# A change to a kernel

A Trainium2 kernel in raw Bass. Each change is traced through the code before it is run; then its result is given, and at the end why.

## The inputs

From the reference program:

~~~python
D_MODEL = 1024
BATCH = 1
SEQ = 512
DEPTH = 1
DEC_BATCH = 8
DEC_SEQ = 4
PAST_LEN = 2048
PAGE_SIZE = 128
N_META = 16
MIX_WIDTH = D_MODEL
ATT_DIM = 64
ATT_WIDTH = MIX_WIDTH // 2
ATT_HEADS = ATT_WIDTH // ATT_DIM
IDX_HEADS = 8
IDX_DIM = 64
TOPK_MAX = 256
RET_DK = 128
RET_DV = 128
RET_WIDTH = MIX_WIDTH - ATT_WIDTH
RET_HEADS = RET_WIDTH // RET_DV
CHUNK = 128
Q_BLOCK = 128
D_FF = 2816
ROPE_BASE = 10000.0
LN_EPS = 1e-5
GN_EPS = 1e-5
ALPHA = (2.0 * DEPTH) ** 0.25
BETA = (8.0 * DEPTH) ** -0.25
IN_SPLITS = (ATT_WIDTH, ATT_WIDTH, ATT_WIDTH, IDX_HEADS * IDX_DIM, IDX_DIM, IDX_HEADS,
             RET_HEADS * RET_DK, RET_HEADS * RET_DK, RET_WIDTH, RET_WIDTH)
IN_COLS = sum(IN_SPLITS)
kernel_name = "hymba_dsa_retention_macaron_step"
_drawn_inputs = setup_inputs
def setup_inputs(seed: int = 0) -> dict:
    key = jax.random.key(seed)
    ks = jax.random.split(key, 24)
    f32 = jnp.float32
    n_pages = PAST_LEN // PAGE_SIZE
    n_used = DEC_BATCH * n_pages
    n_pool = n_used + max(1, n_used // 4)
    def nrm(k, shape, scale):
        return jax.random.normal(k, shape, f32) * scale
    page_table = jax.random.permutation(ks[6], n_pool)[:n_used].reshape(DEC_BATCH, n_pages).astype(jnp.int32)
    return {
        "x_prompt": nrm(ks[0], (BATCH, SEQ, D_MODEL), 1.0),
        "x_sample": nrm(ks[1], (DEC_BATCH, DEC_SEQ, D_MODEL), 1.0),
        "cache_k": nrm(ks[2], (DEPTH, n_pool, PAGE_SIZE, ATT_HEADS, ATT_DIM), 1.0),
        "cache_v": nrm(ks[3], (DEPTH, n_pool, PAGE_SIZE, ATT_HEADS, ATT_DIM), 1.0),
        "cache_idx_k": nrm(ks[4], (DEPTH, n_pool, PAGE_SIZE, IDX_DIM), 1.0),
        "state_ret": nrm(ks[5], (DEPTH, DEC_BATCH, RET_HEADS, RET_DK, RET_DV), 0.5),
        "page_table": page_table,
        "meta_tokens": nrm(ks[7], (N_META, D_MODEL), 1.0),
        "ffn1_w_gate": nrm(ks[8], (DEPTH, D_MODEL, D_FF), D_MODEL ** -0.5),
        "ffn1_w_up": nrm(ks[9], (DEPTH, D_MODEL, D_FF), D_MODEL ** -0.5),
        "ffn1_w_down": nrm(ks[10], (DEPTH, D_FF, D_MODEL), BETA * D_FF ** -0.5),
        "ln1_g": 1.0 + nrm(ks[11], (DEPTH, D_MODEL), 0.02),
        "ln1_b": nrm(ks[12], (DEPTH, D_MODEL), 0.02),
        "w_in": nrm(ks[13], (DEPTH, D_MODEL, IN_COLS), D_MODEL ** -0.5),
        "w_out": nrm(ks[14], (DEPTH, MIX_WIDTH, D_MODEL), BETA * MIX_WIDTH ** -0.5),
        "ln2_g": 1.0 + nrm(ks[15], (DEPTH, D_MODEL), 0.02),
        "ln2_b": nrm(ks[16], (DEPTH, D_MODEL), 0.02),
        "ffn2_w_gate": nrm(ks[17], (DEPTH, D_MODEL, D_FF), D_MODEL ** -0.5),
        "ffn2_w_up": nrm(ks[18], (DEPTH, D_MODEL, D_FF), D_MODEL ** -0.5),
        "ffn2_w_down": nrm(ks[19], (DEPTH, D_FF, D_MODEL), BETA * D_FF ** -0.5),
        "ln3_g": 1.0 + nrm(ks[20], (DEPTH, D_MODEL), 0.02),
        "ln3_b": nrm(ks[21], (DEPTH, D_MODEL), 0.02),
    }
def setup_inputs(seed=0):
    import zlib
    import numpy as np
    out = dict(_drawn_inputs(seed))
    spreads = {}
    factors = {'ln2_g': 2.83, 'ln2_b': 2.817, 'ln3_g': 2.952, 'ln3_b': 2.748}
    for name, (base, spread) in spreads.items():
        noise = np.random.default_rng([zlib.crc32(name.encode()), seed]).standard_normal(out[name].shape)
        drawn = base * np.exp(spread * noise) if base else spread * noise
        out[name] = __import__('jax').numpy.asarray(drawn.astype(out[name].dtype))
    for name, factor in factors.items():
        out[name] = (out[name] * factor).astype(out[name].dtype)
    return out
~~~

## The kernel

This version passes the check below. Parts that the changes do not touch are left out, as marked.

~~~python
from contextlib import ExitStack, contextmanager
import numpy as np
import concourse.bass as bass
from concourse import mybir
ALU = mybir.AluOpType
ACT = mybir.ActivationFunctionType
AX = mybir.AxisListType
F32 = mybir.dt.float32
F32R = mybir.dt.float32r
I32 = mybir.dt.int32
P = 128
D, SEQ, META, DFF = 1024, 512, 16, 2816
NB, NQ, PAST, PAGE = 8, 4, 2048, 128
NPAGE = PAST // PAGE
NS = NB * NQ
TAIL = SEQ + META - 512
T = 512 + NS + TAIL
HALF = T // 2
SMP, TL = 512, 512 + NS
KT, FT = D // P, DFF // P
AH, AD, RH = 8, 64, 4
TOPK_P, TOPK_S = 128, 256
ALPHA = 2.0 ** 0.25
EPS = 1e-5
QI, KW, Q, K, V, RQ, RK, RV, G, ZT = 0, 4, 5, 9, 13, 17, 21, 25, 29, 33
FIRST = 9
NEVER, TAKEN = -1e30, -3e38
KEYS = PAST + NQ
CUT = [0, 5, 10, NPAGE]
CH, NCH = KEYS // 6, 6
LGW = (NPAGE + 1) * 32
ACC_AT = [None, 0, 256, 640, 1152]
ACC_W = 1680
CONSTS = {}
# ... lines 35 to 40 left out
CONST_W = _at
@contextmanager
def loop(eng, count, steps):
    start = [(t, t.n, k) for t, k in steps]
    with eng.Fori(0, count) as i:
        for t, n, k in start:
            t.n = i * k + n
        yield i
    for t, n, k in start:
        t.n = n + count * k
class Tally:
    def __init__(self, sem, n=0):
        self.sem, self.n = sem, n
    def up(self, k=1):
        self.n = self.n + k
        return self.n
def build(nc, x_t, wg1, wu1, wd1, wg2, wu2, wd2, w_in, w_out, k_pool, v_pool, i_pool, state, pages,
          consts, rope_tab, ret_tab, acc_tab, y_o, k_o, v_o, i_o, rp_o, rs_o):
    wgs, wus, wds = [wg1, wg2], [wu1, wu2], [wd1, wd2]
    with ExitStack() as ctx:
        def sb(name, cols, dt=F32):
            return ctx.enter_context(nc.sbuf_tensor(name, [P, cols], dt))
        sems = {}
        def sem(name):
            if name not in sems:
                sems[name] = ctx.enter_context(nc.semaphore(name))
            return sems[name]
        xbuf = sb("xbuf", KT * T)
        rbuf_at = nc.sbuf_base
        rbuf, big = sb("rbuf", KT * T), sb("big", ZT * T)
        wring, dring = sb("wring", 4 * 1024), sb("dring", 2 * FT * P)
        lg_at = nc.sbuf_base
        lg, sc, mxb = sb("lg", NB * LGW), sb("sc", KEYS), sb("mxb", 512)
        assert KT * T + 2048 <= NB * LGW + KEYS + 512
        acc = sb("acc", ACC_W)
        scr_at = nc.sbuf_base
        scr = sb("scr", 4144)
        cst = sb("cst", CONST_W)
        wi_t, wsel, qibd, qbd = sb("wi_t", 40), sb("wsel", 64), sb("qibd", 256), sb("qbd", 256)
        mask_t, small = sb("mask_t", LGW), sb("small", 160)
        def over(name, cols, offset):
            return nc.alloc_sbuf_tensor_at(name, [P, cols], F32R, offset=offset)
        x_high, x_low = over("x_high", KT * T, rbuf_at), over("x_low", KT * T, lg_at)
        w_high, w_low = over("w_high", 2048, scr_at + 2 * T * 4), over("w_low", 2048, lg_at + KT * T * 4)
        pt = ctx.enter_context(nc.sbuf_tensor("pt", [1, NB * NPAGE], I32))
        ps = ctx.enter_context(nc.psum_tensor("ps", [P, 8, 512], F32))
        def c(name):
            a, w = CONSTS[name]
            return cst[:, a:a + w]
        def tiles(buf, n, at=0):
            return buf[:, at:at + n * T].rearrange("p (k t) -> p k t", t=T)
        x, r0, z = tiles(xbuf, KT), tiles(rbuf, KT), tiles(big, ZT)
        h, rbig, mix = tiles(big, FT), tiles(big, KT), r0
        rs = [r0, rbig, r0]
        def halves(ap):
            return ap.rearrange("p (a n) -> p a n", a=2)
        def pair(p):
            return ps[:, 2 * p:2 * p + 2, 0:HALF]
        ident, ones = c("ident"), c("ones")
        lng = c("ln").rearrange("p (n k) -> p n k", n=6)
        xh, xl = tiles(x_high, KT), tiles(x_low, KT)
        wh, wl = (w[:, :].rearrange("p (s n) -> p s n", s=2) for w in (w_high, w_low))
        w4 = wring[:, :].rearrange("p (s n) -> p s n", s=4)
        d2 = dring[:, :].rearrange("p (s n) -> p s n", s=2)
        kv = dring[:, 0:4096].rearrange("p (s n) -> p s n", s=8)
        st = dring[:, 4096:5632].rearrange("p (s n) -> p s n", s=3)
        s_buf = tiles(scr, 2)
        y_buf = tiles(scr, 2, 2 * T)
        sq = tiles(scr, 2, 4 * T)
        rstd = scr[:, 6 * T:7 * T]
        kid = scr[:, 0:T]
# ... lines 112 to 134 left out
        def acc_ap(t):
            w = 128 * (t + 1) if t < 4 else 528
            return acc[0:(P if t < 4 else TAIL), ACC_AT[t]:ACC_AT[t] + w]
        block = ctx.enter_context(nc.Block())
        def page_reg(eng, at):
            return eng.value_load(pt[0:1, bass.ds(at, 1)], min_val=0, max_val=k_pool.shape[0] - 1)
        def index_pages(eng, pr):
            if pr >= 2:
                eng.wait_ge(sem("x_done"), KT)
            for b2 in range(2):
                with eng.Fori(0, NPAGE // 4) as i:
                    for j in range(4):
                        pg = page_reg(eng, i * 4 + (2 * pr + b2) * NPAGE + j)
                        eng.dma_start(kis[pr // 2][64 * b2:64 * b2 + 64, pr % 2, bass.ds(i * (4 * PAGE) + j * PAGE, PAGE)],
                                      i_pool[bass.ds(pg, 1)].rearrange("a p n -> (a p) n")) \
                            .then_inc(sem(f"ki_in{pr}"), 16)
        @block.sync
        def _(sp):
            free = [Tally(sem(f"w_free{s}")) for s in range(4)]
            sp.dma_start(pt[:, :], pages).then_inc(sem("pages_in"), 16)
            def weight(s, src, first=False):
                if not first:
                    sp.wait_ge(free[s].sem, free[s].up())
                sp.dma_start(w4[:, s, :], src).then_inc(sem(f"w_in{s}"), 16)
            def ffn_loads(m):
                for s in range(4):
                    f, up = divmod(s, 2)
                    weight(s, (wus if up else wgs)[m][f], first=(m == 0))
                with loop(sp, FT // 2 - 1, [(f, 1) for f in free]) as i:
                    for s in range(4):
                        f, up = divmod(s, 2)
                        weight(s, (wus if up else wgs)[m][bass.ds(i * 2 + 2 + f, 1)].rearrange("a p n -> (a p) n"))
                dfree = [Tally(sem(f"d_free{s}"), 4 * m) for s in range(2)]
                if m == 1:
                    for s in range(8):
                        sp.wait_ge(sem(f"kv_free{s}"), 4 * NB)
                    sp.wait_ge(sem("st_out0"), 48)
                    sp.wait_ge(sem("st_out1"), 48)
                    sp.wait_ge(sem("st_out2"), 32)
                for s in range(2):
                    sp.dma_start(d2[:, s, :], wds[m][s]).then_inc(sem(f"d_in{s}"), 16)
                with loop(sp, KT // 2 - 1, [(d, 1) for d in dfree]) as i:
                    for s in range(2):
                        sp.wait_ge(dfree[s].sem, dfree[s].up())
                        sp.dma_start(d2[:, s, :], wds[m][bass.ds(i * 2 + 2 + s, 1)].rearrange("a p n -> (a p) n")) \
                            .then_inc(sem(f"d_in{s}"), 16)
            ffn_loads(0)
            sp.wait_ge(sem("pages_in"), 16)
            for t in range(FIRST):
                weight(t % 4, w_in[t])
                if t == 3:
                    index_pages(sp, 3)
            for s in range(2):
                sp.wait_ge(sem(f"d_free{s}"), 4)
            kvf = [Tally(sem(f"kv_free{s}")) for s in range(8)]
            def kv_page(s, at, pool, first=False):
                if not first:
                    sp.wait_ge(kvf[s].sem, kvf[s].up())
                pg = page_reg(sp, at)
                sp.dma_start(kv[:, s, :], pool[bass.ds(pg, 1)].rearrange("a p n -> (a p) n")) \
                    .then_inc(sem(f"kv_in{s}"), 16)
# ... lines 196 to 206 left out
            sp.wait_ge(sem("z_done"), ZT)
            sp.dma_start(k_o, z[:, K:K + 4, :]).then_inc(sem("kvi_out"), 16)
            sp.dma_start(v_o, z[:, V:V + 4, :]).then_inc(sem("kvi_out"), 16)
            sp.dma_start(i_o, z[0:64, KW, :]).then_inc(sem("kvi_out"), 16)
# ... lines 211 to 223 left out
            sp.wait_ge(sem("y_out"), 16 * KT)
            sp.wait_ge(sem("kvi_out"), 48)
            sp.wait_ge(sem("rp_out"), 16)
            for s in range(3):
                sp.wait_ge(sem(f"st_out{s}"), 16 * ((NB - s + 2) // 3))
        @block.tensor
        def _(pe):
            w_in_t = [Tally(sem(f"w_in{s}")) for s in range(4)]
            d_in_t = [Tally(sem(f"d_in{s}")) for s in range(2)]
            kv_in_t = [Tally(sem(f"kv_in{s}")) for s in range(8)]
            hdone, rdone = Tally(sem("h_done")), Tally(sem("r_done"))
            zdone = Tally(sem("z_done"))
            pe.sem_inc(sem("sq_free"), 2)
            def mm(out, lhs, rhs, start=True, stop=True, **kw):
                return nc.tensor.matmul(out, lhs, rhs, start=start, stop=stop, **kw)
            def tr(out, in_, k0, k1):
                return nc.tensor.transpose(out, in_, ident[k0:k1, k0:k1])
            def wide(p, wt, kn, src):
                for a in range(2):
                    for k in range(kn):
                        last = mm(ps[:, 2 * p + a, 0:HALF], wt[:, k * P:(k + 1) * P],
                                  src[:, k, a * HALF:(a + 1) * HALF], k == 0, k == kn - 1)
                return last
            def weight(s):
                pe.wait_ge(w_in_t[s].sem, w_in_t[s].up(16))
            def wide_split(p, s):
                for a in range(2):
                    for k in range(KT):
                        for j, (w_, x_) in enumerate(((wh, xh), (wh, xl), (wl, xh))):
                            last = mm(ps[:, 2 * p + a, 0:HALF], w_[:, s, k * P:(k + 1) * P],
                                      x_[:, k, a * HALF:(a + 1) * HALF], k + j == 0, k == KT - 1 and j == 2)
                return last
            def ffn(m):
                hdone.n = FT * m
                pe.wait_ge(sem("xl_done"), KT * (m + 1))
                wl_done = Tally(sem("wl_done"), 2 * FT * m)
                for w in w_in_t:
                    w.up(16 * FT // 2)
                with loop(pe, FT // 2, [(wl_done, 4), (hdone, 2)]):
                    for j in range(2):
                        pe.wait_ge(sem("h_done"), hdone.up())
                        for up in range(2):
                            pe.wait_ge(sem("wl_done"), wl_done.up())
                            wide_split(2 * up + j, up).then_inc(sem(f"w_free{2 * j + up}"), 1)
                pe.wait_ge(sem("h_done"), 2 + FT * (m + 1))
                rdone.n = KT * 2 * m
                with loop(pe, KT // 2, [(w, 16) for w in d_in_t] + [(rdone, 2)]):
                    for j in range(2):
                        pe.wait_ge(sem("r_done"), rdone.up())
                        pe.wait_ge(d_in_t[j].sem, d_in_t[j].up(16))
                        wide(j, d2[:, j, :], FT, h).then_inc(sem(f"d_free{j}"), 1)
                norm(2 * m)
            def norm(n):
                r = rs[n]
                for d in range(KT):
                    pe.wait_ge(sem("r_done"), 2 + KT * n + d + 1)
                    for a in range(2):
                        last = mm(ps[:, 4 + a, 0:HALF], c("mean"), r[:, d, a * HALF:(a + 1) * HALF],
                                  d == 0, d == KT - 1)
                last.then_inc(sem("mean_full"), 1)
                for d in range(KT):
                    pe.wait_ge(sem("sq_done"), KT * n + d + 1)
                    for a in range(2):
                        last = mm(ps[:, 6 + a, 0:HALF], c("mean"), sq[:, d % 2, a * HALF:(a + 1) * HALF],
                                  d == 0, d == KT - 1)
                    last.then_inc(sem("sq_free"), 1)
                pe.wait_ge(sem("x_done"), KT * (n + 1))
# ... lines 291 to 293 left out
            def first_tile(t):
                weight(t % 4)
                if t >= 2:
                    pe.wait_ge(sem("z_done"), t - 1)
                wide(t % 2, w4[:, t % 4, :], KT, x).then_inc(sem(f"w_free{t % 4}"), 1)
            for t in range(Q):
                first_tile(t)
            pe.wait_ge(sem("z_done"), Q)
# ... lines 302 to 324 left out
            pe.wait_ge(sem("z_done"), FIRST)
# ... lines 326 to 355 left out
                    pe.wait_ge(sem("z_done"), zdone.up())
# ... lines 357 to 366 left out
            pe.wait_ge(sem("z_done"), ZT)
# ... lines 368 to 405 left out
            def ret_in(cn, t0, n):
                for hd in range(RH):
                    last = mm(ps[0:n, 0, hd * P:hd * P + n], z[:, RK + hd, t0:t0 + n], z[:, RQ + hd, t0:t0 + n])
                last.then_inc(sem("inner_full"), 1)
                for hd in range(RH):
                    last = tr(ps[0:n, 1, hd * P:(hd + 1) * P], z[:, RK + hd, t0:t0 + n], 0, P)
                last.then_inc(sem("kt_full"), 1)
            def ret_out(cn, n):
                pe.wait_ge(sem("rn_done"), cn + 1)
                for hd in range(RH):
                    last = tr(ps[:, 4, hd * P:hd * P + n], rn_b[0:n, hd * P:(hd + 1) * P], 0, n)
                last.then_inc(sem("rt_full"), 1)
# ... lines 418 to 509 left out
            def sample_turn(g):
                pe.wait_ge(sem("so_att"), g + 1)
                if g:
                    pe.wait_ge(sem("so_done"), 2 * g)
                tr(ps[0:64, 5, 0:P] if g else ps[0:64, 3, 0:P], kz_b[:, 64 * g:64 * g + 64], 0, P) \
                    .then_inc(sem("so_turned"), 1)
# ... lines 516 to 535 left out
                pe.wait_ge(sem("r_done"), KT + d + 1)
# ... lines 537 to 540 left out
        def _(act):
# ... lines 542 to 545 left out
            act.wait_ge(sem("cst_in"), 16)
            def ev(out, in_, func=ACT.Copy, **kw):
                return nc.scalar.activation(out, in_, func, **kw)
            def weight_high(s):
                act.wait_ge(w_in_t[s].sem, w_in_t[s].up(16))
                ev(wh[:, s % 2, :], w4[:, s, :]).then_inc(sem("wh_done"), 1)
            def ffn(m):
                frees = [Tally(sem(f"w_free{s}"), seen[m][s]) for s in range(4)]
                def tile(j, more):
                    for up in range(2):
                        f = frees[2 * j + up]
                        act.wait_ge(f.sem, f.up())
                        if more:
                            weight_high(2 * (1 - j) + up)
                    ev(halves(s_buf[:, j, :]), pair(j), ACT.Silu).then_inc(sem("s_done"), 1)
                with loop(act, FT // 2 - 1, [(f, 1) for f in frees] + [(w, 16) for w in w_in_t]):
                    tile(0, True)
                    tile(1, True)
                tile(0, True)
                tile(1, False)
                dn = [Tally(sem(f"d_free{j}"), 4 * m) for j in range(2)]
                with loop(act, KT // 2, [(d_, 1) for d_ in dn]):
                    for j in range(2):
                        act.wait_ge(dn[j].sem, dn[j].up())
                        ev(halves(y_buf[:, j, :]), pair(j), scale=0.5).then_inc(sem("y_done"), 1)
                norm(2 * m)
            def norm(n):
                r = rs[n]
                cd, sf = Tally(sem("c_done"), KT * n), Tally(sem("sq_free"), KT * n)
                with loop(act, KT // 2, [(cd, 2), (sf, 2)]) as i:
                    for j in range(2):
                        act.wait_ge(cd.sem, cd.up())
                        act.wait_ge(sf.sem, sf.up())
                        ev(sq[:, j, :], r[:, bass.ds(i * 2 + j, 1), :].rearrange("p a n -> p (a n)"), ACT.Square) \
                            .then_inc(sem("sq_done"), 1)
                act.wait_ge(sem("sq_free"), 2 + KT * (n + 1))
                ev(halves(rstd), pair(3), ACT.Sqrt, bias=c("eps")).then_inc(sem("std_done"), 1)
                if n == 1:
                    weight_high(0)
                    weight_high(1)
                nd = Tally(sem("n_done"), KT * n)
                with loop(act, KT, [(nd, 1)]) as i:
                    act.wait_ge(nd.sem, nd.up())
                    if n == 1:
                        ev(xh[:, bass.ds(i, 1), :].rearrange("p a n -> p (a n)"),
                           r[:, bass.ds(i, 1), :].rearrange("p a n -> p (a n)"), ACT.Identity,
                           scale=lng[:, 2, bass.ds(i, 1)], bias=lng[:, 3, bass.ds(i, 1)])
                    ev(x[:, bass.ds(i, 1), :].rearrange("p a n -> p (a n)"),
                       r[:, bass.ds(i, 1), :].rearrange("p a n -> p (a n)"), ACT.Identity,
                       scale=lng[:, 2 * n, bass.ds(i, 1)], bias=lng[:, 2 * n + 1, bass.ds(i, 1)]) \
                        .then_inc(sem("x_done"), 1)
            seen = [[0] * 4, [OUT_W[s] + 2 for s in range(4)]]
            w_in_t = [Tally(sem(f"w_in{s}")) for s in range(4)]
            act.wait_ge(sem("x_in"), 16)
            weight_high(0)
            for k in range(KT):
                ev(xh[:, k, :], x[:, k, :]).then_inc(sem("xh_done"), 1)
            weight_high(1)
            ffn(0)
            def first_tile(t):
                act.wait_ge(sem(f"w_free{t % 4}"), 11 + t // 4 + 1)
                if t == KW:
                    for lo in (0, 64):
                        ev(halves(kid[lo:lo + 64, :]), ps[0:64, 2 * (t % 2):2 * (t % 2) + 2, 0:HALF]) \
                            .then_inc(sem("kid_done"), 1)
                ev(halves(z[:, t, :]), pair(t % 2)).then_inc(sem("z_done"), 1)
            for t in range(Q):
                first_tile(t)
# ... lines 614 to 630 left out
            for g in range(2):
# ... lines 632 to 637 left out
                if g == 0:
                    for ch in range(NCH):
                        act.wait_ge(sem("sw_full"), ch + 1)
                        ev(sc[0:NS, ch * CH:(ch + 1) * CH], ps[0:NS, 6 + ch % 2, 0:CH]).then_inc(sem("sw_g0"), 1)
            wf = [Tally(sem("w_free0"), 14), Tally(sem("w_free1"), 13), Tally(sem("w_free2"), 13)]
            kf = Tally(sem("kv_free7"))
            with loop(act, NB, [(w, 1) for w in wf] + [(kf, 2)]) as i:
                for j in range(3):
                    act.wait_ge(wf[j].sem, wf[j].up())
                    ev(halves(z[:, bass.ds(i * 3 + FIRST + j, 1), :].rearrange("p a n -> p (a n)")), pair(j)) \
                        .then_inc(sem("z_done"), 1)
# ... lines 649 to 667 left out
                act.wait_ge(sem("z_done"), ZT)
# ... lines 669 to 678 left out
            def probs(u, hd, t):
                p, n, w = u % 2, (P if t < 4 else TAIL), (128 * (t + 1) if t < 4 else 528)
                act.wait_ge(sem("nmx_done"), u + 1)
                ev(l_b[0:n, p, 0:w], l_b[0:n, p, 0:w], ACT.Exp, bias=nmx[0:n, p:p + 1],
                   accum_out=ssum[0:n, p:p + 1]).then_inc(sem("ae_done"), 1)
# ... lines 684 to 693 left out
            def out(u, hd, t):
                p, n, lo, q0 = u % 2, (P if t < 4 else TAIL), 64 * (hd % 2), (128 * t if t < 4 else TL)
                act.wait_ge(sem("ao_full"), u + 1)
                ev(mix[lo:lo + 64, hd // 2, q0:q0 + n], ps[lo:lo + 64, 6 + p, 0:n]).then_inc(sem("ao_done"), 1)
# ... lines 698 to 703 left out
                    out(u - 2, *units[u - 2])
            w_in_t = [Tally(sem(f"w_in{s}"), 16 * seen[1][s]) for s in range(4)]
            norm(1)
            ffn(1)
        @block.vector
        def _(dve):
            v = nc.vector
            own = Tally(sem("dve_own"))
            def seq(ins):
                ins.then_inc(own.sem, 1)
                dve.wait_ge(own.sem, own.up())
            dve.sem_inc(sem("h_done"), 2)
            dve.sem_inc(sem("r_done"), 2)
            seq(v.memset(qibd[:, :], 0.0))
            seq(v.memset(qbd[:, :], 0.0))
            dve.wait_ge(sem("cst_in"), 16)
            def row(ap, i):
                return ap[:, bass.ds(i, 1), :].rearrange("p a n -> p (a n)")
            wh_done = Tally(sem("wh_done"))
            def weight_low(s):
                dve.wait_ge(wh_done.sem, wh_done.up())
                v.tensor_tensor(wl[:, s % 2, :], w4[:, s, :], wh[:, s % 2, :].bitcast(F32), ALU.subtract) \
                    .then_inc(sem("wl_done"), 1)
            def x_lows(ready):
                for k in range(KT):
                    dve.wait_ge(ready, k + 1 if ready is sem("xh_done") else KT + k + 1)
                    v.tensor_tensor(xl[:, k, :], x[:, k, :], xh[:, k, :].bitcast(F32), ALU.subtract) \
                        .then_inc(sem("xl_done"), 1)
            def ffn(m):
                weight_low(0)
                x_lows(sem("x_done") if m else sem("xh_done"))
                weight_low(1)
                sd = Tally(sem("s_done"), FT * m)
                def tile(f, j, more):
                    if more:
                        weight_low(2 * (1 - j))
                        weight_low(2 * (1 - j) + 1)
                    dve.wait_ge(sd.sem, sd.up())
                    v.tensor_tensor(halves(row(h, f)), halves(s_buf[:, j, :]), pair(2 + j), ALU.mult) \
                        .then_inc(sem("h_done"), 1)
                with loop(dve, FT // 2 - 1, [(sd, 2), (wh_done, 4)]) as i:
                    for j in range(2):
                        tile(i * 2 + j, j, True)
                tile(FT - 2, 0, True)
                tile(FT - 1, 1, False)
                yd = Tally(sem("y_done"), KT * m)
                with loop(dve, KT // 2, [(yd, 2)]) as i:
                    for j in range(2):
                        dve.wait_ge(yd.sem, yd.up())
                        v.scalar_tensor_tensor(row(rs[2 * m], i * 2 + j), row(x, i * 2 + j), ALPHA, y_buf[:, j, :],
                                               ALU.mult, ALU.add).then_inc(sem("r_done"), 1)
                norm(2 * m)
            def norm(n):
                r = rs[n]
                dve.wait_ge(sem("mean_full"), n + 1)
                dve.wait_ge(sem("r_done"), 2 + KT * (n + 1))
                with dve.Fori(0, KT) as i:
                    v.tensor_tensor(halves(row(r, i)), halves(row(r, i)), pair(2), ALU.subtract) \
                        .then_inc(sem("c_done"), 1)
                dve.wait_ge(sem("std_done"), n + 1)
                dve.wait_ge(sem("c_done"), KT * (n + 1))
                seq(v.reciprocal(rstd, rstd))
                with dve.Fori(0, KT) as i:
                    v.tensor_tensor(row(r, i), row(r, i), rstd, ALU.mult).then_inc(sem("n_done"), 1)
            ffn(0)
            dve.wait_ge(sem("z_done"), 4)
# ... lines 770 to 777 left out
            def new_keys(pr):
                for b2 in range(2):
                    lo = 64 * b2
                    c0 = SMP + (2 * pr + b2) * NQ
                    last = v.tensor_copy(kis[pr // 2][lo:lo + 64, pr % 2, PAST:KEYS], kid[lo:lo + 64, c0:c0 + NQ])
                last.then_inc(sem("kin_done"), 1)
# ... lines 784 to 786 left out
            def pair_queries():
                dve.wait_ge(sem("z_done"), FIRST)
                for h2 in range(2):
                    lo = 64 * h2
                    last = v.tensor_copy(qb[lo:lo + 64, :, :, 4 * h2:4 * h2 + 4],
                                         z[lo:lo + 64, Q:Q + 4, SMP:TL].rearrange("p a (b q) -> p a b q", q=NQ))
                last.then_inc(sem("qb_done"), 1)
# ... lines 794 to 866 left out
            def over_pages(func, b):
                return func(mx[:, b * 32:(b + 1) * 32], lgt[:, b, :].rearrange("p (g n) -> p n g", n=32), axis=AX.X)
# ... lines 869 to 887 left out
            def h4(ap, n):
                return ap.rearrange("p (h m) -> p h m", h=RH)[:, :, 0:n]
# ... lines 890 to 910 left out
            def gated(cn, t0, n, bank):
                dve.wait_ge(sem("rt_full"), cn + 1)
                v.tensor_tensor(mix[:, 4:8, t0:t0 + n], h4(ps[:, bank, :], n), z[:, G:G + 4, t0:t0 + n], ALU.mult) \
                    .then_inc(sem("mixr_done"), 1)
# ... lines 915 to 977 left out
            def scaled(u, hd, t):
                p, n, w = u % 2, (P if t < 4 else TAIL), (128 * (t + 1) if t < 4 else 528)
                dve.wait_ge(sem("ae_done"), u + 1)
                seq(v.reciprocal(rcp[0:n, p:p + 1], ssum[0:n, p:p + 1]))
                v.tensor_scalar(l_b[0:n, p, 0:w], l_b[0:n, p, 0:w], rcp[0:n, p:p + 1], None, ALU.mult) \
                    .then_inc(sem("ap_done"), 1)
# ... lines 984 to 1009 left out
            for d in range(KT):
                dve.wait_ge(sem(f"w_free{d % 4}"), OUT_W[d % 4] + d // 4 + 1)
                v.scalar_tensor_tensor(halves(rs[1][:, d, :]), halves(x[:, d, :]), ALPHA, pair(d % 2), ALU.mult, ALU.add) \
                    .then_inc(sem("r_done"), 1)
            norm(1)
            dve.wait_ge(sem("rp_out"), 16)
            ffn(1)
        @block.gpsimd
        def _(pool):
            pool.wait_ge(sem("pages_in"), 16)
            pool.wait_ge(sem("h_done"), 2 + FT)
            for pr in range(3):
                index_pages(pool, pr)
            pool.wait_ge(sem("sw_g1"), NCH)
            pool.memset(lgt[:, :, 512:544], NEVER).then_inc(sem("lg_init"), 1)
            pool.sem_inc(sem("index_done"), 1)
            for s in range(2):
                pool.wait_ge(sem(f"d_free{s}"), 4)
            for s in range(3):
                pool.dma_start(st[:, s, :], state[s]).then_inc(sem(f"st_in{s}"), 16)
            pool.wait_ge(sem("rope_in"), 16)
            pool.wait_ge(sem("z_done"), ZT)
            for u in range(8):
                if u >= 2:
                    pool.wait_ge(sem("rope_done"), u - 1)
                pool.tensor_tensor(zc[:, u % 2, :], z[:, RQ + u, :], cos_t, ALU.mult).then_inc(sem("zc_done"), 1)
            pool.wait_ge(sem("masks_read"), 1)
            pool.dma_start(sc[:, 0:1024], ret_tab).then_inc(sem("ret_in"), 16)
            pool.wait_ge(sem("sr_done"), 5)
            pool.dma_start(rp_o, sr).then_inc(sem("rp_out"), 16)
            for b in range(NB):
                pool.wait_ge(sem("st_new"), b + 1)
                pool.dma_start(rs_o[b], st[:, b % 3, :]).then_inc(sem(f"st_out{b % 3}"), 16)
                if b + 3 < NB:
                    pool.wait_ge(sem(f"st_out{b % 3}"), 16 * (b // 3 + 1))
                    pool.dma_start(st[:, b % 3, :], state[b + 3]).then_inc(sem(f"st_in{b % 3}"), 16)
OUT_W = [11 + 3 + 8, 11 + 2 + 8, 11 + 2 + 8, 11 + 2]
def _tables():
    f = np.float32
    cs = np.zeros((P, CONST_W), f)
    def put(name, a, rows=slice(None)):
        at, w = CONSTS[name]
        cs[rows, at:at + w] = a
    put("ident", np.eye(P))
    put("mean", 1.0 / D)
    put("ones", 1.0)
    rot = np.zeros((P, P), f)
    for m in range(64):
        rot[m + 64, m] = -1.0
        rot[m, m + 64] = 1.0
    put("rot", rot)
    n = np.arange(P)
    put("tri", np.where(n[None, :] <= n[:, None], 0.0, NEVER))
    sel = np.zeros((P, P), f)
    row = np.arange(P)
    sel[64 + (row // NQ) % AH, row] = 1.0
    put("sel", sel)
    mg = np.zeros((P, 2, NS), f)
    for g in range(2):
        mg[row, g, (4 * g + row // 32) * NQ + row % NQ] = AH ** -0.5
    put("maskg", mg.reshape(P, -1))
    own = np.arange(NS) // NQ
    put("blkrow", np.broadcast_to((own[None, :] == np.arange(NB)[:, None]).astype(f)[None], (P, NB, NS)).reshape(P, -1))
    lg = np.log(f(1.0) - f(2.0) ** (f(-5.0) - np.arange(RH, dtype=f))).astype(f).astype(np.float64)
    sc = P ** -0.5
    j = np.arange(NS) % NQ
    dj = j[None, :] - j[:, None]
    same = (own[:, None] == own[None, :]) & (dj >= 0)
    put("decs", np.stack([np.where(same, np.exp(dj * l) * sc, 0) for l in lg], 1).reshape(NS, -1), slice(0, NS))
    put("xis", np.broadcast_to(np.stack([np.exp((j + 1) * l) for l in lg]).reshape(1, -1), (P, RH * NS)))
    put("own", np.where(own[:, None] == own[None, :], 0.0, NEVER), slice(0, NS))
    put("tri4", np.where(np.arange(NQ)[None, :] <= j[:, None], 0.0, NEVER), slice(0, NS))
    put("zeta", np.exp((P - 1 - n)[:, None] * lg[None]) * sc)
    put("zetat", np.exp((TAIL - 1 - np.arange(TAIL))[:, None] * lg[None]) * sc, slice(0, TAIL))
    put("zetas", np.exp((NQ - 1 - j)[:, None] * lg[None]) * sc, slice(0, NS))
    put("gam", np.concatenate([np.exp(L * lg) for L in (P, TAIL, NQ)])[None])
    put("blkcol", (own[:, None] == np.arange(NB)[None]).astype(f), slice(0, NS))
    put("eps", EPS)
    put("hsel", ((row // NQ % AH)[:, None] == np.arange(AH)[None]).astype(f))
    pos = np.concatenate([np.arange(512), PAST + np.arange(NS) % NQ, 512 + np.arange(TAIL)]).astype(f)
    inv = (f(10000.0) ** (-np.arange(64, dtype=f) / f(64))).astype(f)
    ang = (pos[None, :] * inv[:, None]).astype(f)
    ang = np.concatenate([ang, ang])
    rope = np.concatenate([np.cos(ang), np.sin(ang)], 1).astype(f)
    d = n[None, :] - n[:, None]
    dec = np.stack([np.where(d >= 0, np.exp(np.maximum(d, 0) * l) * sc, 0) for l in lg], 1).reshape(P, -1)
    xi = np.broadcast_to(np.stack([np.exp((n + 1) * l) for l in lg]).reshape(1, -1), (P, RH * P))
    ret = np.concatenate([dec, xi], 1).astype(f)
    a0 = np.zeros((P, ACC_W), f)
    for t in (1, 2, 3):
        a0[:, ACC_AT[t] + 128 * t:ACC_AT[t] + 128 * (t + 1)] = np.where(n[None, :] <= n[:, None], 0.0, NEVER)
    a0[0:TAIL, ACC_AT[4] + 512:ACC_AT[4] + 528] = np.where(n[None, :TAIL] <= n[:TAIL, None], 0.0, NEVER)
    return cs, rope, ret, a0
def kernel(**inputs):
# ... lines 1104 to 1106 left out
    def cols(xp, xs):
        return np.concatenate([xp[0:512], xs.reshape(NS, -1), xp[512:]], 0)
    def tiled(w):
        kk, nn = w.shape
        return w.reshape(kk // P, P, nn // P, P).transpose(2, 1, 0, 3).reshape(nn // P, P, kk)
# ... lines 1112 to 1126 left out
        w_in=tiled(wp), w_out=tiled(a["w_out"][0]),
# ... lines 1128 to 1134 left out
    for name, v in ins.items():
        v = np.ascontiguousarray(v)
        arrays["in_" + name] = v
        args[name] = nc.dram_tensor("in_" + name, v.shape, mybir.dt.from_np(v.dtype), kind="ExternalInput").ap()
    for name, shape in outs.items():
        args[name] = nc.dram_tensor("out_" + name, shape, F32, kind="ExternalOutput").ap()
# ... lines 1141 to 1143 left out
    def split(t):
        return np.concatenate([t[0:512], t[TL:T]], 0), t[SMP:TL]
# ... lines 1146 to 1149 left out
    L = SEQ + META
# ... lines 1151 to 1157 left out
~~~

## The check

Each version is built for the chip and then run in the instruction-level simulator with its race detector on. The run must end, and the outputs must be finite and agree with the reference within bounds. A version can fail by a data race, a semaphore race, a deadlock, NaN or inf, wrong values, a read of memory that it has not written, or a refusal by the build. The simulator fills memory that was never written with NaN and refuses most reads of bytes that still belong to an earlier tile.

## Change 1, to the kernel above

~~~diff
--- before.py
+++ after.py
@@ -27,6 +27,8 @@
 NEVER, TAKEN = -1e30, -3e38
 KEYS = PAST + NQ
 CUT = [0, 5, 10, NPAGE]
+DOWN = [1024, 1024, 768]
+FF_W = [FT // 2 + KT] * 3 + [FT // 2]
 CH, NCH = KEYS // 6, 6
 LGW = (NPAGE + 1) * 32
 ACC_AT = [None, 0, 256, 640, 1152]
@@ -67,8 +69,11 @@
             return sems[name]
         xbuf = sb("xbuf", KT * T)
         rbuf_at = nc.sbuf_base
-        rbuf, big = sb("rbuf", KT * T), sb("big", ZT * T)
-        wring, dring = sb("wring", 4 * 1024), sb("dring", 2 * FT * P)
+        rbuf = sb("rbuf", KT * T)
+        h_at = nc.sbuf_base
+        big, dring, mask_t = sb("big", ZT * T), sb("dring", 5632), sb("mask_t", LGW)
+        assert 2 * FT * T <= ZT * T + 5632 + LGW
+        wring = sb("wring", 4 * 1024)
         lg_at = nc.sbuf_base
         lg, sc, mxb = sb("lg", NB * LGW), sb("sc", KEYS), sb("mxb", 512)
         assert KT * T + 2048 <= NB * LGW + KEYS + 512
@@ -77,9 +82,10 @@
         scr = sb("scr", 4144)
         cst = sb("cst", CONST_W)
         wi_t, wsel, qibd, qbd = sb("wi_t", 40), sb("wsel", 64), sb("qibd", 256), sb("qbd", 256)
-        mask_t, small = sb("mask_t", LGW), sb("small", 160)
+        small = sb("small", 160)
         def over(name, cols, offset):
             return nc.alloc_sbuf_tensor_at(name, [P, cols], F32R, offset=offset)
+        h_high, h_low = over("h_high", FT * T, h_at), over("h_low", FT * T, h_at + FT * T * 4)
         x_high, x_low = over("x_high", KT * T, rbuf_at), over("x_low", KT * T, lg_at)
         w_high, w_low = over("w_high", 2048, scr_at + 2 * T * 4), over("w_low", 2048, lg_at + KT * T * 4)
         pt = ctx.enter_context(nc.sbuf_tensor("pt", [1, NB * NPAGE], I32))
@@ -90,7 +96,7 @@
         def tiles(buf, n, at=0):
             return buf[:, at:at + n * T].rearrange("p (k t) -> p k t", t=T)
         x, r0, z = tiles(xbuf, KT), tiles(rbuf, KT), tiles(big, ZT)
-        h, rbig, mix = tiles(big, FT), tiles(big, KT), r0
+        rbig, mix = tiles(big, KT), r0
         rs = [r0, rbig, r0]
         def halves(ap):
             return ap.rearrange("p (a n) -> p a n", a=2)
@@ -98,14 +104,12 @@
             return ps[:, 2 * p:2 * p + 2, 0:HALF]
         ident, ones = c("ident"), c("ones")
         lng = c("ln").rearrange("p (n k) -> p n k", n=6)
-        xh, xl = tiles(x_high, KT), tiles(x_low, KT)
+        xh, xl, hh, hl = tiles(x_high, KT), tiles(x_low, KT), tiles(h_high, FT), tiles(h_low, FT)
         wh, wl = (w[:, :].rearrange("p (s n) -> p s n", s=2) for w in (w_high, w_low))
         w4 = wring[:, :].rearrange("p (s n) -> p s n", s=4)
-        d2 = dring[:, :].rearrange("p (s n) -> p s n", s=2)
         kv = dring[:, 0:4096].rearrange("p (s n) -> p s n", s=8)
         st = dring[:, 4096:5632].rearrange("p (s n) -> p s n", s=3)
         s_buf = tiles(scr, 2)
-        y_buf = tiles(scr, 2, 2 * T)
         sq = tiles(scr, 2, 4 * T)
         rstd = scr[:, 6 * T:7 * T]
         kid = scr[:, 0:T]
@@ -156,6 +160,9 @@
                 if not first:
                     sp.wait_ge(free[s].sem, free[s].up())
                 sp.dma_start(w4[:, s, :], src).then_inc(sem(f"w_in{s}"), 16)
+            def down_chunk(s, src):
+                sp.wait_ge(free[s].sem, free[s].up())
+                sp.dma_start(w4[:, s, 0:DOWN[s]], src[:, s * 1024:s * 1024 + DOWN[s]]).then_inc(sem(f"w_in{s}"), 16)
             def ffn_loads(m):
                 for s in range(4):
                     f, up = divmod(s, 2)
@@ -164,28 +171,18 @@
                     for s in range(4):
                         f, up = divmod(s, 2)
                         weight(s, (wus if up else wgs)[m][bass.ds(i * 2 + 2 + f, 1)].rearrange("a p n -> (a p) n"))
-                dfree = [Tally(sem(f"d_free{s}"), 4 * m) for s in range(2)]
-                if m == 1:
-                    for s in range(8):
-                        sp.wait_ge(sem(f"kv_free{s}"), 4 * NB)
-                    sp.wait_ge(sem("st_out0"), 48)
-                    sp.wait_ge(sem("st_out1"), 48)
-                    sp.wait_ge(sem("st_out2"), 32)
-                for s in range(2):
-                    sp.dma_start(d2[:, s, :], wds[m][s]).then_inc(sem(f"d_in{s}"), 16)
-                with loop(sp, KT // 2 - 1, [(d, 1) for d in dfree]) as i:
-                    for s in range(2):
-                        sp.wait_ge(dfree[s].sem, dfree[s].up())
-                        sp.dma_start(d2[:, s, :], wds[m][bass.ds(i * 2 + 2 + s, 1)].rearrange("a p n -> (a p) n")) \
-                            .then_inc(sem(f"d_in{s}"), 16)
+                for s in range(3):
+                    down_chunk(s, wds[m][0])
+                with loop(sp, KT - 1, [(f, 1) for f in free[:3]]) as i:
+                    for s in range(3):
+                        down_chunk(s, wds[m][bass.ds(i + 1, 1)].rearrange("a p n -> (a p) n"))
             ffn_loads(0)
             sp.wait_ge(sem("pages_in"), 16)
             for t in range(FIRST):
                 weight(t % 4, w_in[t])
                 if t == 3:
                     index_pages(sp, 3)
-            for s in range(2):
-                sp.wait_ge(sem(f"d_free{s}"), 4)
+            sp.wait_ge(sem("w_free2"), FF_W[2])
             kvf = [Tally(sem(f"kv_free{s}")) for s in range(8)]
             def kv_page(s, at, pool, first=False):
                 if not first:
@@ -229,7 +226,6 @@
         @block.tensor
         def _(pe):
             w_in_t = [Tally(sem(f"w_in{s}")) for s in range(4)]
-            d_in_t = [Tally(sem(f"d_in{s}")) for s in range(2)]
             kv_in_t = [Tally(sem(f"kv_in{s}")) for s in range(8)]
             hdone, rdone = Tally(sem("h_done")), Tally(sem("r_done"))
             zdone = Tally(sem("z_done"))
@@ -246,32 +242,37 @@
                 return last
             def weight(s):
                 pe.wait_ge(w_in_t[s].sem, w_in_t[s].up(16))
-            def wide_split(p, s):
+            def wide_split(p, s, high, low, k0=0, kn=KT, total=KT):
                 for a in range(2):
-                    for k in range(KT):
-                        for j, (w_, x_) in enumerate(((wh, xh), (wh, xl), (wl, xh))):
+                    for k in range(kn):
+                        for j, (w_, x_) in enumerate(((wh, high), (wh, low), (wl, high))):
                             last = mm(ps[:, 2 * p + a, 0:HALF], w_[:, s, k * P:(k + 1) * P],
-                                      x_[:, k, a * HALF:(a + 1) * HALF], k + j == 0, k == KT - 1 and j == 2)
+                                      x_[:, k0 + k, a * HALF:(a + 1) * HALF], k0 + k + j == 0,
+                                      k0 + k == total - 1 and j == 2)
                 return last
             def ffn(m):
                 hdone.n = FT * m
                 pe.wait_ge(sem("xl_done"), KT * (m + 1))
-                wl_done = Tally(sem("wl_done"), 2 * FT * m)
-                for w in w_in_t:
-                    w.up(16 * FT // 2)
+                wl_done = Tally(sem("wl_done"), (2 * FT + 3 * KT) * m)
+                for w, n in zip(w_in_t, FF_W):
+                    w.up(16 * n)
                 with loop(pe, FT // 2, [(wl_done, 4), (hdone, 2)]):
                     for j in range(2):
                         pe.wait_ge(sem("h_done"), hdone.up())
                         for up in range(2):
                             pe.wait_ge(sem("wl_done"), wl_done.up())
-                            wide_split(2 * up + j, up).then_inc(sem(f"w_free{2 * j + up}"), 1)
-                pe.wait_ge(sem("h_done"), 2 + FT * (m + 1))
+                            wide_split(2 * up + j, up, xh, xl).then_inc(sem(f"w_free{2 * j + up}"), 1)
+                pe.wait_ge(sem("h_done"), 1 + FT * (m + 1))
+                pe.wait_ge(sem("hl_done"), FT * m + 16)
                 rdone.n = KT * 2 * m
-                with loop(pe, KT // 2, [(w, 16) for w in d_in_t] + [(rdone, 2)]):
+                with loop(pe, KT // 2, [(wl_done, 6), (rdone, 2)]):
                     for j in range(2):
                         pe.wait_ge(sem("r_done"), rdone.up())
-                        pe.wait_ge(d_in_t[j].sem, d_in_t[j].up(16))
-                        wide(j, d2[:, j, :], FT, h).then_inc(sem(f"d_free{j}"), 1)
+                        for s in range(3):
+                            if s == 2:
+                                pe.wait_ge(sem("hl_done"), FT * (m + 1))
+                            pe.wait_ge(sem("wl_done"), wl_done.up())
+                            wide_split(j, (j + s) % 2, hh, hl, 8 * s, DOWN[s] // P, FT).then_inc(sem(f"w_free{s}"), 1)
                 norm(2 * m)
             def norm(n):
                 r = rs[n]
@@ -546,28 +547,38 @@
             act.wait_ge(sem("cst_in"), 16)
             def ev(out, in_, func=ACT.Copy, **kw):
                 return nc.scalar.activation(out, in_, func, **kw)
-            def weight_high(s):
+            def weight_high(s, to, n=1024):
                 act.wait_ge(w_in_t[s].sem, w_in_t[s].up(16))
-                ev(wh[:, s % 2, :], w4[:, s, :]).then_inc(sem("wh_done"), 1)
+                ev(wh[:, to, 0:n], w4[:, s, 0:n]).then_inc(sem("wh_done"), 1)
             def ffn(m):
                 frees = [Tally(sem(f"w_free{s}"), seen[m][s]) for s in range(4)]
-                def tile(j, more):
+                def hidden(f, j, down=False):
                     for up in range(2):
-                        f = frees[2 * j + up]
-                        act.wait_ge(f.sem, f.up())
-                        if more:
-                            weight_high(2 * (1 - j) + up)
+                        w = frees[2 * j + up]
+                        act.wait_ge(w.sem, w.up())
+                        weight_high(up if down else 2 * (1 - j) + up, up)
                     ev(halves(s_buf[:, j, :]), pair(j), ACT.Silu).then_inc(sem("s_done"), 1)
-                with loop(act, FT // 2 - 1, [(f, 1) for f in frees] + [(w, 16) for w in w_in_t]):
-                    tile(0, True)
-                    tile(1, True)
-                tile(0, True)
-                tile(1, False)
-                dn = [Tally(sem(f"d_free{j}"), 4 * m) for j in range(2)]
-                with loop(act, KT // 2, [(d_, 1) for d_ in dn]):
-                    for j in range(2):
-                        act.wait_ge(dn[j].sem, dn[j].up())
-                        ev(halves(y_buf[:, j, :]), pair(j), scale=0.5).then_inc(sem("y_done"), 1)
+                    act.wait_ge(hdone.sem, hdone.up())
+                    ev(hh[:, bass.ds(f, 1), :].rearrange("p a n -> p (a n)"), s_buf[:, j, :]).then_inc(sem("hh_done"), 1)
+                def output(j, more=True):
+                    for s in range(3):
+                        w = frees[s]
+                        act.wait_ge(w.sem, w.up())
+                        if more or s == 0:
+                            nxt = (s + 2) % 3
+                            weight_high(nxt, (j + s) % 2, DOWN[nxt])
+                    ev(halves(s_buf[:, j, :]), pair(j), scale=0.5).then_inc(sem("y_done"), 1)
+                hdone = Tally(sem("h_done"), 2 + FT * m)
+                with loop(act, FT // 2 - 1, [(w, 1) for w in frees] + [(w, 16) for w in w_in_t] + [(hdone, 2)]) as i:
+                    hidden(i * 2, 0)
+                    hidden(i * 2 + 1, 1)
+                hidden(FT - 2, 0)
+                hidden(FT - 1, 1, True)
+                with loop(act, KT // 2 - 1, [(w, 2) for w in frees[:3]] + [(w, 32) for w in w_in_t[:3]]):
+                    output(0)
+                    output(1)
+                output(0)
+                output(1, False)
                 norm(2 * m)
             def norm(n):
                 r = rs[n]
@@ -581,8 +592,8 @@
                 act.wait_ge(sem("sq_free"), 2 + KT * (n + 1))
                 ev(halves(rstd), pair(3), ACT.Sqrt, bias=c("eps")).then_inc(sem("std_done"), 1)
                 if n == 1:
-                    weight_high(0)
-                    weight_high(1)
+                    weight_high(0, 0)
+                    weight_high(1, 1)
                 nd = Tally(sem("n_done"), KT * n)
                 with loop(act, KT, [(nd, 1)]) as i:
                     act.wait_ge(nd.sem, nd.up())
@@ -597,13 +608,13 @@
             seen = [[0] * 4, [OUT_W[s] + 2 for s in range(4)]]
             w_in_t = [Tally(sem(f"w_in{s}")) for s in range(4)]
             act.wait_ge(sem("x_in"), 16)
-            weight_high(0)
+            weight_high(0, 0)
             for k in range(KT):
                 ev(xh[:, k, :], x[:, k, :]).then_inc(sem("xh_done"), 1)
-            weight_high(1)
+            weight_high(1, 1)
             ffn(0)
             def first_tile(t):
-                act.wait_ge(sem(f"w_free{t % 4}"), 11 + t // 4 + 1)
+                act.wait_ge(sem(f"w_free{t % 4}"), FF_W[t % 4] + t // 4 + 1)
                 if t == KW:
                     for lo in (0, 64):
                         ev(halves(kid[lo:lo + 64, :]), ps[0:64, 2 * (t % 2):2 * (t % 2) + 2, 0:HALF]) \
@@ -704,6 +715,7 @@
                     out(u - 2, *units[u - 2])
             w_in_t = [Tally(sem(f"w_in{s}"), 16 * seen[1][s]) for s in range(4)]
             norm(1)
+            act.wait_ge(sem("kvi_out"), 48)
             ffn(1)
         @block.vector
         def _(dve):
@@ -720,9 +732,9 @@
             def row(ap, i):
                 return ap[:, bass.ds(i, 1), :].rearrange("p a n -> p (a n)")
             wh_done = Tally(sem("wh_done"))
-            def weight_low(s):
+            def weight_low(s, to, n=1024):
                 dve.wait_ge(wh_done.sem, wh_done.up())
-                v.tensor_tensor(wl[:, s % 2, :], w4[:, s, :], wh[:, s % 2, :].bitcast(F32), ALU.subtract) \
+                v.tensor_tensor(wl[:, to, 0:n], w4[:, s, 0:n], wh[:, to, 0:n].bitcast(F32), ALU.subtract) \
                     .then_inc(sem("wl_done"), 1)
             def x_lows(ready):
                 for k in range(KT):
@@ -730,28 +742,38 @@
                     v.tensor_tensor(xl[:, k, :], x[:, k, :], xh[:, k, :].bitcast(F32), ALU.subtract) \
                         .then_inc(sem("xl_done"), 1)
             def ffn(m):
-                weight_low(0)
+                weight_low(0, 0)
                 x_lows(sem("x_done") if m else sem("xh_done"))
-                weight_low(1)
-                sd = Tally(sem("s_done"), FT * m)
-                def tile(f, j, more):
-                    if more:
-                        weight_low(2 * (1 - j))
-                        weight_low(2 * (1 - j) + 1)
+                weight_low(1, 1)
+                sd, hd = Tally(sem("s_done"), FT * m), Tally(sem("hh_done"), FT * m)
+                def hidden(f, j, down=False):
+                    for up in range(2):
+                        weight_low(up if down else 2 * (1 - j) + up, up)
                     dve.wait_ge(sd.sem, sd.up())
-                    v.tensor_tensor(halves(row(h, f)), halves(s_buf[:, j, :]), pair(2 + j), ALU.mult) \
+                    v.tensor_tensor(halves(s_buf[:, j, :]), halves(s_buf[:, j, :]), pair(2 + j), ALU.mult) \
                         .then_inc(sem("h_done"), 1)
-                with loop(dve, FT // 2 - 1, [(sd, 2), (wh_done, 4)]) as i:
-                    for j in range(2):
-                        tile(i * 2 + j, j, True)
-                tile(FT - 2, 0, True)
-                tile(FT - 1, 1, False)
+                    dve.wait_ge(hd.sem, hd.up())
+                    v.tensor_tensor(row(hl, f), s_buf[:, j, :], row(hh, f).bitcast(F32), ALU.subtract) \
+                        .then_inc(sem("hl_done"), 1)
+                def output(d, j, more=True):
+                    for s in range(3):
+                        if more or s == 0:
+                            nxt = (s + 2) % 3
+                            weight_low(nxt, (j + s) % 2, DOWN[nxt])
+                    dve.wait_ge(yd.sem, yd.up())
+                    v.scalar_tensor_tensor(row(rs[2 * m], d), row(x, d), ALPHA, s_buf[:, j, :],
+                                           ALU.mult, ALU.add).then_inc(sem("r_done"), 1)
+                with loop(dve, FT // 2 - 1, [(sd, 2), (wh_done, 4), (hd, 2)]) as i:
+                    hidden(i * 2, 0)
+                    hidden(i * 2 + 1, 1)
+                hidden(FT - 2, 0)
+                hidden(FT - 1, 1, True)
                 yd = Tally(sem("y_done"), KT * m)
-                with loop(dve, KT // 2, [(yd, 2)]) as i:
-                    for j in range(2):
-                        dve.wait_ge(yd.sem, yd.up())
-                        v.scalar_tensor_tensor(row(rs[2 * m], i * 2 + j), row(x, i * 2 + j), ALPHA, y_buf[:, j, :],
-                                               ALU.mult, ALU.add).then_inc(sem("r_done"), 1)
+                with loop(dve, KT // 2 - 1, [(yd, 2), (wh_done, 6)]) as i:
+                    output(i * 2, 0)
+                    output(i * 2 + 1, 1)
+                output(KT - 2, 0)
+                output(KT - 1, 1, False)
                 norm(2 * m)
             def norm(n):
                 r = rs[n]
@@ -1013,6 +1035,9 @@
                     .then_inc(sem("r_done"), 1)
             norm(1)
             dve.wait_ge(sem("rp_out"), 16)
+            dve.wait_ge(sem("kvi_out"), 48)
+            for s in range(3):
+                dve.wait_ge(sem(f"st_out{s}"), 16 * ((NB - s + 2) // 3))
             ffn(1)
         @block.gpsimd
         def _(pool):
@@ -1023,8 +1048,7 @@
             pool.wait_ge(sem("sw_g1"), NCH)
             pool.memset(lgt[:, :, 512:544], NEVER).then_inc(sem("lg_init"), 1)
             pool.sem_inc(sem("index_done"), 1)
-            for s in range(2):
-                pool.wait_ge(sem(f"d_free{s}"), 4)
+            pool.wait_ge(sem("w_free2"), FF_W[2])
             for s in range(3):
                 pool.dma_start(st[:, s, :], state[s]).then_inc(sem(f"st_in{s}"), 16)
             pool.wait_ge(sem("rope_in"), 16)
@@ -1043,7 +1067,7 @@
                 if b + 3 < NB:
                     pool.wait_ge(sem(f"st_out{b % 3}"), 16 * (b // 3 + 1))
                     pool.dma_start(st[:, b % 3, :], state[b + 3]).then_inc(sem(f"st_in{b % 3}"), 16)
-OUT_W = [11 + 3 + 8, 11 + 2 + 8, 11 + 2 + 8, 11 + 2]
+OUT_W = [FF_W[0] + 3 + 8, FF_W[1] + 2 + 8, FF_W[2] + 2 + 8, FF_W[3] + 2]
 def _tables():
     f = np.float32
     cs = np.zeros((P, CONST_W), f)
~~~

### Trace

1. Hunks in order.
- Constants: `DOWN`, and `FF_W = [FT // 2 + KT] * 3 + [FT // 2]` = [19, 19, 19, 11].
- Allocation: `big`, `dring` (5632), `mask_t` made adjacent. `h_high`, `h_low` laid over them, `d2`/`y_buf`/`h` removed.
- sync: `down_chunk` sends down weights through `w4` slots 0 to 2 with `w_free`/`w_in`. `d_free`, `d_in` and the kv/state waits go.
- tensor: `wide_split` takes any source. The down phase waits `hl_done`, `wl_done`, increments `w_free0..2`, and writes pairs 0 and 1.
- scalar: `weight_high(s, to, n)`, `hidden`, `output`, the `hh_done` write, `first_tile` on `FF_W`, a wait on `kvi_out`.
- vector: `weight_low`, `hidden`, `output`, waits on `kvi_out` and `st_out`.
- gpsimd: wait on `w_free2`. `OUT_W` is rebased on `FF_W`.

2. Layout. 2·22·560 = 24640 columns of halves against 18480 + 5632 + 544 = 24656, so the assert holds. The old `dring` was 2·22·128 = 5632, the same size, so the SBUF total does not grow.

3. Load counts on sync. The first four loads have no wait. Ten trips leave each `free` at 10. The first `down_chunk` waits 11, its seven trips wait 12 to 18, and `w_in[0]` waits 19. Slot 3 waits 11 for `w_in[3]`. These match `FF_W`. Tensor's old `16 * FT // 2` becomes `16 * n`, equal to the 19 or 11 loads issued in each FFN.

4. Does `wh` get overwritten early in the hidden phase? For f = 0, scalar waits `w_free0`, then copies slot 2 into `wh[0]`; waits `w_free1`, then copies slot 3 into `wh[1]`. Each wait means the reader of that half ended. Tile 21 passes `down=True` and takes slots 0 and 1 after `w_free2` and `w_free3`. Closed by `act.wait_ge(w.sem, w.up())`.

5. Down phase. Chunk c = 3d + s is multiplied from half `(j + s) % 2`: 0,1,0 then 1,0,1, alternating. After chunk c scalar copies chunk c+2, slot `(s + 2) % 3`, into the same half. d = 0: slots 2, 0, 1. d = 6, s = 1 and 2 load chunks 21 and 22. d = 7, s = 0 loads chunk 23, the last. Vector mirrors this. `wh_done`: 2 + 40 + 4 + 18 + 3 + 1 = 68 = 2·22 + 3·8, tensor's `(2 * FT + 3 * KT)`. Loop steps of 2 for frees, 32 for `w_in_t` and 6 for `wh_done` agree.

6. Could `s_buf` be reused too soon? Scalar's SiLU at f waits `w_free` of tile f. Tensor reached that only after `wl_done` for tile f, which vector issues in `hidden(f-1)`, behind the `hl` subtraction of f-2. The Trainium skill's PSUM page gives VectorE a strict FIFO queue, which supports this order. In the down phase, `hl_done >= FT` precedes chunk 2 of d = 0, and d >= 2 is held by `rdone`. Closed.

7. Could PSUM pairs clash at the hidden/down border? Tensor waits `h_done >= 1 + 22` = 23, so tile 20 is multiplied and pair 0 read. Before d = 1 it has waited for all `hl_done`, so tile 21 is finished and pair 1 is free. Closed.

8. The low halves now live through the down phase. `w_low` starts 4480 columns after `lg_at`, past `lg` (8·544 = 4352). Gpsimd's `index_pages` starts after `h_done >= 2 + FT`. The placement of `kis` is left out, so no clash is shown.

9. Second FFN. `hh`/`hl` overwrite `big`, `dring` and `mask_t`. Scalar's own reads of `rbig` are covered through `x_done`, which vector awaits in `x_lows` before the `h_done` that scalar's writes wait for; `kvi_out` is waited on scalar, and `st_out` on vector. Closed as far as printed.

10. Now the consumers of `w_free` between the two FFNs. At the end of `ffn(0)`, `w_free0..2` stand at 19 instead of 11. `first_tile` uses `FF_W[t % 4] + t // 4 + 1`: t = 0 waits 20, t = 8 waits 22. After nine tiles the values are 22, 21, 21, 13.

11. Next in scalar's program, for tiles 9 to 32: `wf = [Tally(sem("w_free0"), 14), Tally(sem("w_free1"), 13), Tally(sem("w_free2"), 13)]`. No hunk touches this line. 14 = 11 + 3 and 13 = 11 + 2 were the old totals. The new ones would be 22, 21, 21. What does the wait now hold back?

12. Trip 0, j = 0: waits `w_free0 >= 15`, but `first_tile(8)` already required 22, so it passes at once. j = 1 waits 14 against 21, j = 2 waits 14 against 21. A middle trip, i = 4: 19, 18, 18, all below the standing counts. The last trip, i = 7: 22, 21, 21, satisfied even if tensor has done none of tiles 9 to 32.

13. Behind those waits stands `ev(halves(z[:, ... FIRST + j ...]), pair(j))`, reading banks 0/1, 2/3, 4/5. Tensor writes those banks for the same tiles, and its completion increment on `w_free` was the link. Does something else link them? The instruction before is the `sw_g0` copy under `sw_full`, which orders score chunks, not tile 9's projection. The loop also has a `kv_free7` wait among left-out lines. It counts pages, and in the printed order it comes after the three evacuations of a trip. Tensor's `pe.wait_ge(sem("z_done"), zdone.up())` is the reverse direction: scalar's premature `z_done` even releases tensor to write.

14. So scalar reads PSUM with no order against the matmul writing it. The PSUM page of the Trainium skill says TensorE writing and ScalarE reading one bank and quadrant at once collide. Stale `z` would follow too, but the unordered accesses come first.

15. Other fixed counts: `seen[1]` and the output projection use `OUT_W`, now on `FF_W`, and are consistent. `OUT_W[0] + d // 4 + 1` = 31 for d = 0 agrees with 19 + 3 + 8 prior releases.

16. Weighing: the new FFN counts closed. The stale bases 14, 13, 13 remove the ordering of 24 tile evacuations on every schedule. The forecast is a data race on PSUM banks at tile 9 or soon after; wrong values rank behind it, and a semaphore race is less apt since each wait is simply already met.

Verdict before the run: it fails with a data race (chance of passing: 3 in 100).

### Result

The version failed with a data race.

~~~text
PsumBankConflict: PSUM bank conflict (core 0): PE WRITE(ps) and the earlier Activation READ(ps) both use PSUM bank 0, partitions 0-31, and nothing orders them: the earlier instruction is Activation instruction #222 and engine PE is only synchronized with Activation instructions through #221.
Prior Instruction I-4693 : ACT Activation out=[dt.float32@big_set:R[Activation_tmp_4691][[18480, 128], [1, 560]]] in=[dt.float32@ps_set:[[4096, 128], [512, 2], [1, 280]], 0, 1, 0] func=ActivationFunctionType.Copy  update:S[z_done]++1
Current Instruction I-2225 :  PE Matmult wait:S[z_done]>=R[PE_tmp_2222] out=[dt.float32@ps_set:[[4096, 128], [1, 280]]] in=[dt.float32@xbuf_set:[[4480, 128], [1, 280]], dt.float32@wring_set:[[4096, 128], [1, 128]]] start_tensor_calc=True stop_tensor_calc=False tile_size=(128, 128) tile_position=(0, 0) 
~~~

## Trying a fix

Steps 11 to 13 found this: Activation #222, the bank 0 read updating `z_done`, is an evacuation in the `wf` loop, and PE, synchronized only through #221, overwrites that bank. The bases 14, 13, 13 must become `FF_W` plus 3, 2, 2; no other printed base is stale.

~~~diff
--- before.py
+++ after.py
@@ -651,5 +651,5 @@
                         act.wait_ge(sem("sw_full"), ch + 1)
                         ev(sc[0:NS, ch * CH:(ch + 1) * CH], ps[0:NS, 6 + ch % 2, 0:CH]).then_inc(sem("sw_g0"), 1)
-            wf = [Tally(sem("w_free0"), 14), Tally(sem("w_free1"), 13), Tally(sem("w_free2"), 13)]
+            wf = [Tally(sem("w_free0"), FF_W[0] + 3), Tally(sem("w_free1"), FF_W[1] + 2), Tally(sem("w_free2"), FF_W[2] + 2)]
             kf = Tally(sem("kv_free7"))
             with loop(act, NB, [(w, 1) for w in wf] + [(kf, 2)]) as i:
~~~

The bases become 22, 21, 21, so trip 0 waits 23, 22, 22 and trip 7 waits 30, 29, 29, the totals `OUT_W` already assumes. Each evacuation then follows its own matmul, and its `z_done` frees the bank only afterwards. No buffer moves and no deadlock appears in the count. The remaining risk is a second fault behind this one: left-out uses of `mask_t`, which now lies under `h_low`, or a left-out fixed count. A pass is likely. Chance of passing: 87 in 100.

The patched version passed the check.

The pass confirms that bases of 22, 21, 21 end the reported conflict in the simulator; the patched version was not run on a chip. The patch cures the fault: it restores each evacuation's wait for its own matmul and gives up nothing of the split down projection. The fear about `mask_t` and left-out fixed counts produced no failure, but the run does not show how those left-out lines order their accesses. Tensor's releases for tiles 9 to 32 also stand in left-out lines; the eight per slot are read from the 8 in `OUT_W`.

## Why change 1 failed

Where a wait alone must hold for one particular release, its count must include every release that comes before that one on the semaphore. The rule comes from the code: a wait for at least a count passes once the count is reached, whichever releases made it up. Before the change the down weights used `dring` and `d_free`, so the literals agreed with the releases and each wait held for its own tile.

The fault is real on a chip: the code lets scalar copy old PSUM contents into `z`, and the Trainium skill's PSUM page says that a TensorE write and a ScalarE read of one bank and quadrant at once collide and return wrong data.

The trace in hindsight. Steps 10 to 12 decided it, and their counts hold.

Step 13 reaches the right conclusion but is false in "The instruction before is the `sw_g0` copy": that copy is guarded by `if g == 0`, and the pass g = 1 follows, with part of its body left out. Its claims that `kv_free7` "counts pages" and comes after the evacuations rested on left-out lines; the message settles that nothing ordered the pair. Step 8 left the placement of `kis` open and step 9 closed only as far as printed. The patched version keeps both unchanged and passed, which settles them for the simulator only.

To carry over. When a change adds or removes releases on a semaphore shared by later phases, recompute the starting count of every later waiter, including literal bases such as `14` and `13` in lines the diff does not touch.
